# A change to a kernel

A Trainium2 kernel in Tile. Each change is traced through the code before it is run; then its result is given, and at the end why.

## The inputs

From the reference program:

~~~python
D_MODEL = 1024
BATCH = 1
SEQ = 256
DEPTH = 2
BRANCH_WIDTH = 512
N_BRANCH = 3
CHUNK = 128
GLA_CHUNK = 64
SSM_INNER = BRANCH_WIDTH
SSM_HEAD_DIM = 64
SSM_HEADS = SSM_INNER // SSM_HEAD_DIM
SSM_GROUPS = 2
SSM_STATE = 64
SSM_CONV = 4
SSM_CONV_DIM = SSM_INNER + 2 * SSM_GROUPS * SSM_STATE
RET_HEADS = 8
RET_HEAD_DIM = BRANCH_WIDTH // RET_HEADS
RET_DIM = RET_HEADS * RET_HEAD_DIM
ROPE_BASE = 10000.0
GLA_HEADS = 4
GLA_KEY = BRANCH_WIDTH // 2
GLA_VAL = BRANCH_WIDTH
GLA_KEY_HEAD = GLA_KEY // GLA_HEADS
GLA_VAL_HEAD = GLA_VAL // GLA_HEADS
GLA_RANK = 16
GLA_GATE_NORMALIZER = 16.0
D_FF = 2816
FFN_CONV = 3
IN_SIZES = (SSM_INNER, SSM_CONV_DIM, SSM_HEADS,
            RET_DIM, RET_DIM, RET_DIM, RET_DIM,
            GLA_KEY, GLA_KEY, GLA_VAL, GLA_VAL, GLA_RANK,
            N_BRANCH * D_MODEL)
N_IN = 1288 + 2048 + 1552 + 3072
RMS_EPS = 1e-6
GN_EPS = 1e-5
kernel_name = "hybrid_ssd_retention_gla_convffn"
_drawn_inputs = setup_inputs
def setup_inputs(seed: int = 0) -> dict:
    key = jax.random.key(seed)
    ks = jax.random.split(key, 24)
    L, D = DEPTH, D_MODEL
    nrm = lambda k, shape, scale: jax.random.normal(k, shape, jnp.float32) * scale
    gain = lambda k, shape: 1.0 + 0.02 * jax.random.normal(k, shape, jnp.float32)
    dt0 = jnp.exp(jax.random.uniform(ks[5], (L, SSM_HEADS), jnp.float32, math.log(1e-3), math.log(1e-1)))
    return {
        "x": jax.random.normal(ks[0], (BATCH, SEQ, D), jnp.float32),
        "norm_mix_g": gain(ks[1], (L, D)),
        "w_in": nrm(ks[2], (L, D, N_IN), D ** -0.5),
        "ssm_conv_w": nrm(ks[3], (L, SSM_CONV, SSM_CONV_DIM), SSM_CONV ** -0.5),
        "ssm_conv_b": nrm(ks[4], (L, SSM_CONV_DIM), 0.02),
        "ssm_dt_bias": dt0 + jnp.log(-jnp.expm1(-dt0)),
        "ssm_a_log": jnp.log(jax.random.uniform(ks[6], (L, SSM_HEADS), jnp.float32, 1.0, 16.0)),
        "ssm_d": gain(ks[7], (L, SSM_HEADS)),
        "ssm_norm_g": gain(ks[8], (L, SSM_INNER)),
        "ret_norm_g": gain(ks[9], (L, RET_DIM)),
        "gla_w_alpha2": nrm(ks[10], (L, GLA_RANK, GLA_KEY), GLA_RANK ** -0.5),
        "gla_b_alpha": nrm(ks[11], (L, GLA_KEY), 0.02),
        "gla_norm_g": gain(ks[12], (L, GLA_VAL)),
        "w_branch": nrm(ks[13], (L, N_BRANCH, BRANCH_WIDTH, D), BRANCH_WIDTH ** -0.5),
        "b_gate": nrm(ks[14], (L, N_BRANCH, D), 0.02),
        "w_out": nrm(ks[15], (L, D, D), D ** -0.5),
        "norm_ffn_g": gain(ks[16], (L, D)),
        "w_up": nrm(ks[17], (L, D, 2 * D_FF), D ** -0.5),
        "ffn_conv_w": nrm(ks[18], (L, FFN_CONV, 2 * D_FF), FFN_CONV ** -0.5),
        "ffn_conv_b": nrm(ks[19], (L, 2 * D_FF), 0.02),
        "w_down": nrm(ks[20], (L, D_FF, D), D_FF ** -0.5),
        "norm_f_g": gain(ks[21], (D,)),
    }
def setup_inputs(seed=0):
    import zlib
    import numpy as np
    out = dict(_drawn_inputs(seed))
    spreads = {}
    factors = {'ssm_conv_b': 3.016,
     'ssm_d': 5.953,
     'ssm_norm_g': 4.003,
     'ret_norm_g': 6.458,
     'gla_b_alpha': 8.0,
     'gla_norm_g': 6.543,
     'b_gate': 7.423,
     'norm_ffn_g': 2.957,
     'ffn_conv_b': 2.997,
     'norm_f_g': 2.743}
    for name, (base, spread) in spreads.items():
        noise = np.random.default_rng([zlib.crc32(name.encode()), seed]).standard_normal(out[name].shape)
        drawn = base * np.exp(spread * noise) if base else spread * noise
        out[name] = jnp.asarray(drawn.astype(out[name].dtype))
    for name, factor in factors.items():
        out[name] = (out[name] * factor).astype(out[name].dtype)
    return out
~~~

## The kernel

This version passes the check below. Parts that the changes do not touch are left out, as marked.

~~~python
from contextlib import ExitStack
import numpy as np
import concourse.bass as bass
import concourse.tile as tile
from concourse import mybir
from concourse._compat import with_exitstack
F32 = mybir.dt.float32
F32R = mybir.dt.float32r
I32 = mybir.dt.int32
AF = mybir.ActivationFunctionType
ALU = mybir.AluOpType
AX = mybir.AxisListType
PSUM = bass.MemoryType.PSUM
P = 128
D = 1024
T = 256
L = 2
KT = D // P
DFF = 2816
NF = DFF // P
FFN_LAG = 3
DOWN_END = ((3, 0, 0), (2, 0, 0), (3, 0, 1), (2, 0, 1), (3, 1, 0), (2, 1, 0), (1, 0, 0), (1, 0, 1),
            (3, 1, 1), (2, 1, 1), (1, 1, 0), (1, 1, 1))
CLOSE_END = ((3, 0, 0), (2, 0, 0), (3, 1, 0), (2, 1, 0), (4, 0, 1), (3, 0, 1), (1, 0, 0), (1, 1, 0),
             (4, 1, 1), (3, 1, 1), (2, 1, 1), (2, 0, 1), (1, 0, 1), (1, 1, 1))
LOOK = 5
WARM = 5
LATE = (0, 2, 8, 10, 4, 12, 6, 14)
N = (3, 8, 3, 5, 3, 2)
W = (4, 5, 4, 4, 1, 6, 5, 3, 5, 3, 3, 4, 3, 2, 6, 2, 6, 2, 4, 5, 8)
LOG1P_S = 0.5172772839546543
LOG1P = ((-1.2049802447162148, 0.11629285040593651), (0.5220252657911469, 0.2974621813364158),
         (-0.7399953659695312, 0.7266829301594961), (-0.043988158896055944, 0.87599851566743))
C_Z, C_XBC, C_DT, C_RQ, C_RK, C_RV, C_RG = 0, 512, 1280, 1288, 1800, 2312, 2824
C_GQ, C_GK, C_GV, C_GR, C_LR, C_GATE = 3336, 3592, 3848, 4360, 4872, 4888
PO = {}
_at = 0
for _n, _w in (("mix_g", 8), ("ffn_g", 8), ("b_gate", 24), ("conv_w", 24), ("conv_b", 6),
               ("ssm_g", 4), ("ret_g", 4), ("gla_g", 4), ("b_alpha", 2), ("fconv_w", 132), ("fconv_b", 44),
               ("dt_bias", 8), ("a_log", 8), ("ssm_d", 8)):
    PO[_n] = _at
    _at += _w
NP = _at
PIECE = 1024
FIRST = 512
REST = 9
X_AT = 40
NFIRST = 2
RAW_BUFS = 4
W_BUFS = 6
NEG = -1e30
CO_ID, CO_GM, CO_TRI, CO_RST = 0, 128, 256, 384
NC_CONST = 640
def _chunk_plan():
    plan = []
    def tok(*names):
        for name in names:
            plan.extend([(name, 0, 2048), (name, 1, 2048)])
    def gates(b):
        plan.extend([("gate", 4 * b + j, 2048) for j in range(4)])
    def branch(b):
        plan.extend([("branch", 2 * b + j, 2048) for j in range(2)])
    for j in (2, 0, 1):
        plan.append(("xbc", j, 2048))
    plan.append(("small", 0, 512))
    tok("z")
    gates(0)
    tok("rq", "rk", "rv", "rg")
    branch(0)
    plan += [("gq", 0, 2048), ("gk", 0, 2048)]
    tok("gv", "gr")
    for b in (1, 2):
        gates(b)
        branch(b)
    for j in range(4):
        plan.append(("out", j, 2048))
    for j in range(NF):
        plan += [("up", j, 2048)]
        if j >= FFN_LAG:
            plan += [("down", j - FFN_LAG, 1024)]
    plan += [("down", j, 1024) for j in range(NF - FFN_LAG, NF)]
    return plan
PLAN = _chunk_plan()
PIECES = []
PIECE_AT = {}
for _l in range(L):
    for _n, (_kind, _j, _w) in enumerate(PLAN):
        _step = FIRST if _l == 0 and _n < NFIRST else PIECE
        PIECE_AT[_l, _kind, _j] = len(PIECES), _step
        PIECES += [(_l, _n, _o, min(_step, _w - _o)) for _o in range(0, _w, _step)]
@with_exitstack
def hybrid_trunk(ctx: ExitStack, tc: tile.TileContext, xT_in, x_in, wall, par, wa2, cst, phase, dret, fin, out):
    nc = tc.nc
    cpool = ctx.enter_context(tc.tile_pool(name="cpool", bufs=1))
    wpool = ctx.enter_context(tc.tile_pool(name="wpool", bufs=W_BUFS))
    mix = ctx.enter_context(tc.tile_pool(name="mix", bufs=1))
    tmp = ctx.enter_context(tc.tile_pool(name="tmp", bufs=4))
    sm = ctx.enter_context(tc.tile_pool(name="sm", bufs=2))
    ps = ctx.enter_context(tc.tile_pool(name="ps", bufs=4, space=PSUM))
    xt = cpool.tile([P, 2, D], F32, name="xt")
    params = [cpool.tile([P, NP], F32, name=f"par{l}") for l in range(L)]
    cs = cpool.tile([P, NC_CONST], F32, name="cs")
    ident = cs[:, CO_ID:CO_ID + P]
    rst = cs[:, CO_RST:CO_RST + T]
    tri = cs[:, CO_TRI:CO_TRI + P]
    pick_r = cpool.tile([40, 8], F32R, name="pick_r")
    pick = cpool.tile([P, 8], F32, name="pick")
    ones = cpool.tile([P, T], F32, name="ones")
    nc.gpsimd.memset(ones, 1.0)
    gmask = cpool.tile([P, P], I32, name="gmask")
    lb = cpool.tile([P, 4], F32, name="lb")
    for i, (c, _) in enumerate(LOG1P):
        nc.gpsimd.memset(lb[:, i:i + 1], c)
    slots = []
    for i, n in enumerate((KT, KT, 4)):
        h = cpool.tile([P, n, T], F32R, name=f"slot_h{i}")
        lo = cpool.tile([P, n, T], F32R, name=f"slot_l{i}")
        slots.append((h, lo))
    loaded = {}
    before = {}
    def piece(p):
        while len(loaded) < min(p + 1 + LOOK, len(PIECES)):
# ... lines 123 to 126 left out
            raw = wpool.tile([P, PIECE], F32, name="raw", tag="raw", bufs=RAW_BUFS)
            hi = wpool.tile([P, PIECE], F32R, name="whi", tag="whi")
            lo = wpool.tile([P, PIECE], F32R, name="wlo", tag="wlo")
# ... lines 130 to 138 left out
        return loaded[p]
    def weight(l, kind, idx, k, cols):
        o = k * cols
        p, step = PIECE_AT[l, kind, idx]
        c = slice(o % step, o % step + cols)
        return (a[:, c] for a in piece(p + o // step))
    def mm_tile():
        return ps.tile([P, 512], F32, name="mm", tag="mm", bufs=4)
    def mx_tile():
        return ps.tile([P, 512], F32, name="mx", tag="mx", bufs=4)
    def t_main():
        return tmp.tile([P, 512], F32, name="tm", tag="tm", bufs=4)
    def t_mix():
        return tmp.tile([P, 512], F32, name="tx", tag="tx", bufs=4)
    def tok_tile(tag):
        return mix.tile([P, 2, 512], F32, name=tag, tag=tag)
    def two(a):
        return a.rearrange("p (j t) -> p j t", j=2)
    def bc2(r_bc):
        return r_bc.unsqueeze(1).to_broadcast([P, 2, T])
    def chan_steps(l, kind, idx, act, acc, ks, nk=KT, cols=256, width=256, col0=0):
        ah, al = act
        nj = width // P
        for k in ks:
            wh, wl = weight(l, kind, idx, k, cols)
            for j in range(nj):
                c = slice(col0 + j * P, col0 + (j + 1) * P)
                o = acc[:, j * T:(j + 1) * T]
                first, last = k == 0 and j == 0, k == nk - 1 and j == nj - 1
                nc.tensor.matmul(o, lhsT=wh[:, c], rhs=ah[:, k, :], start=first, stop=False)
                nc.tensor.matmul(o, lhsT=wh[:, c], rhs=al[:, k, :], start=False, stop=False)
                nc.tensor.matmul(o, lhsT=wl[:, c], rhs=ah[:, k, :], start=False, stop=last)
    def chan_major(l, kind, idx, act, nk=KT, **more):
        acc = mm_tile()
        for k in range(0, nk, 2):
            chan_steps(l, kind, idx, act, acc, (k, k + 1), nk, **more)
            if k < nk - 2:
                yield
        return acc
    def chan_two(l, kind, idx, act, take):
        acc = [mm_tile() for _ in range(2)]
        for n in LATE:
            i, k = n // 8, n % 8
            chan_steps(l, kind, idx[i], act, acc[i], (k, k + 1))
            if k == KT - 2:
                take(idx[i], acc[i])
            yield
    def narrow(l, act):
        ah, al = act
        acc = mm_tile()
        both = piece(PIECE_AT[l, "small", 0][0])[0].rearrange("p (k c) -> p k c", c=P)
        for k in range(KT):
            def low():
                nc.tensor.matmul(acc[:64, :T], lhsT=both[:, k, :64], rhs=al[:, k, :], start=False, stop=False)
            if k == KT - 1:
                low()
            nc.tensor.matmul(acc[:, :T], lhsT=both[:, k, :], rhs=ah[:, k, :], start=(k == 0), stop=(k == KT - 1))
            if k < KT - 1:
                low()
        return acc
    def tok_major(l, kind, act, half=0):
        ah, al = act
        acc = [mm_tile() for _ in range(2)]
        for k in range(KT):
            wh, wl = weight(l, kind, 2 * half + k // 4, k % 4, 512)
            for t in range(2):
                c = slice(t * P, (t + 1) * P)
                first, last = k == 0, k == KT - 1
                nc.tensor.matmul(acc[t], lhsT=ah[:, k, c], rhs=wh, start=first, stop=False)
                nc.tensor.matmul(acc[t], lhsT=ah[:, k, c], rhs=wl, start=False, stop=False)
                nc.tensor.matmul(acc[t], lhsT=al[:, k, c], rhs=wh, start=False, stop=last)
            if k < KT - 1:
                yield
        return acc
    def rsqrt(src, n, scale, eps):
        v, y, a = (sm.tile([P, 16], F32, name=q, tag=q, bufs=3)[:, :n] for q in ("rs_v", "rs_y", "rs_a"))
        nc.vector.tensor_scalar(v, src, scale, eps, ALU.mult, ALU.add)
        nc.vector.tensor_scalar(y.bitcast(I32), v.bitcast(I32), -0.5, float(0x5F3759DF), ALU.mult, ALU.add)
        for _ in range(3):
            nc.vector.tensor_tensor(a, y, y, ALU.mult)
            nc.vector.scalar_tensor_tensor(a, a, -0.5, v, ALU.mult, ALU.mult)
            nc.vector.scalar_tensor_tensor(y, a, 1.5, y, ALU.add, ALU.mult)
        return y
    def log1p(e, q, p):
        n = e.shape[-1]
        for i, (_, m) in enumerate(LOG1P):
            qi = q[:, (i % 2) * n:(i % 2 + 1) * n]
            nc.scalar.activation(qi, e, AF.Square, scale=LOG1P_S, bias=lb[:, i:i + 1])
            nc.vector.scalar_tensor_tensor(p, qi, m, p if i else e, ALU.add, ALU.mult)
    def split_scaled(h, lo, src, g):
        nc.scalar.activation(h, src, AF.Copy, scale=g)
        nc.vector.scalar_tensor_tensor(lo, src, g, h.bitcast(F32), ALU.mult, ALU.subtract)
    class Norm:
        def __init__(self, g, slot):
            self.g, self.slot = g, slot
            self.r_bc = None
        def spread(self, src):
            r = rsqrt(src, 2, 1.0 / D, 1e-6)
            rh = sm.tile([P, 2], F32, name="rh", tag="rh")
            nc.vector.tensor_scalar(rh, r, 0.5, None, ALU.mult)
            dg = sm.tile([P, T], F32, name="dg", tag="sq1", bufs=1)
            for t in range(2):
                nc.vector.tensor_scalar(dg[:, t * P:(t + 1) * P], ident, r[:, t:t + 1], None, ALU.mult)
            yield self.late
            pb = mx_tile()
            nc.tensor.matmul(pb[:, :T], lhsT=ones[:, :P], rhs=dg, start=True, stop=True)
            r_bc = sm.tile([P, T], F32, name="r_bc", tag="r_bc", bufs=1)
            nc.scalar.copy(r_bc, pb[:, :T])
            self.r, self.rh, self.r_bc = r, rh, r_bc
    class FirstNorm(Norm):
        late = N[1]
        def __init__(self, g, slot):
            super().__init__(g, slot)
            self.acc = sm.tile([P, 512], F32, name="sqacc", tag="sqacc", bufs=1)
            self.x = [mix.tile([P, 4, T], F32, name="x_t", tag=q) for q in ("m_lo", "m_hi")]
        def ahead(self, j):
            o = 2 * (j % 2)
            x = self.x[j // 2][:, o:o + 2, :]
            nc.sync.dma_start(x, xT_in[:, 2 * j:2 * j + 2, :])
            for i in range(2):
                k = 2 * j + i
                split_scaled(self.slot[0][:, k, :], self.slot[1][:, k, :], x[:, i, :], self.g[:, k:k + 1])
        def square(self, j):
            sq = self.acc if j == 0 else t_main()
            o = 2 * (j % 2)
            nc.scalar.activation(two(sq), self.x[j // 2][:, o:o + 2, :], AF.Square)
            if j:
                nc.gpsimd.tensor_tensor(self.acc, self.acc, sq, ALU.add)
        def factor(self):
            s1 = sm.tile([P, T], F32, name="sq1", tag="sq1", bufs=1)
            nc.gpsimd.tensor_tensor(s1, self.acc[:, :T], self.acc[:, T:], ALU.add)
            yield N[0]
            pv = mx_tile()
            for t in range(2):
                nc.tensor.matmul(pv[:, t:t + 1], lhsT=s1[:, t * P:(t + 1) * P], rhs=ones[:, 0:1],
                                 start=(t == 0), stop=(t == 1))
            yield from self.spread(pv[:, 0:2])
    def grow(ss, c, t, acc):
        x = xt[:, t, 512 * c:512 * c + 512]
        nc.vector.tensor_tensor(x, x, acc, ALU.add)
        sq = t_main()
        nc.scalar.activation(sq, x, AF.Square, accum_out=ss[:, 2 * c + t:2 * c + t + 1])
        return x
    class TokNorm(Norm):
        late = N[4]
        def __init__(self, g, slot):
            super().__init__(g, slot)
            self.ss = sm.tile([P, 4], F32, name="xss", tag="xss")
        def add(self, c, t, acc):
            grow(self.ss, c, t, acc)
        def turn(self, c):
            for q in (2 * c, 2 * c + 1):
                pt = mx_tile()
                for j in range(2):
                    for t in range(2):
                        nc.tensor.transpose(pt[:, j * T + t * P:j * T + (t + 1) * P],
                                            xt[:, t, (2 * q + j) * P:(2 * q + j + 1) * P], ident)
                for j in range(2):
                    k = 2 * q + j
                    split_scaled(self.slot[0][:, k, :], self.slot[1][:, k, :], pt[:, j * T:(j + 1) * T],
                                 self.g[:, k:k + 1])
        def turn_late(self, c):
            self.turn(c)
            yield 1
        def factor(self):
            s2 = sm.tile([P, 2], F32, name="xs2", tag="xs2")
            nc.vector.tensor_tensor(s2, self.ss[:, 0:2], self.ss[:, 2:4], ALU.add)
            yield from self.spread(s2)
    class Final:
        def __init__(self):
            self.g = mix.tile([P, D], F32, name="fin_g", tag="m_lo")
            nc.sync.dma_start(self.g, fin)
            self.ss = sm.tile([P, 4], F32, name="xss", tag="xss")
        def add(self, c, t, acc):
            x = grow(self.ss, c, t, acc)
            eng = nc.vector if c == t == 1 else nc.gpsimd
            eng.tensor_tensor(x, x, self.g[:, 512 * c:512 * c + 512], ALU.mult)
        def finish(self, t):
            s1 = sm.tile([P, 1], F32, name="xs1", tag="xs2")
            nc.vector.tensor_tensor(s1, self.ss[:, t:t + 1], self.ss[:, 2 + t:3 + t], ALU.add)
            r = rsqrt(s1, 1, 1.0 / D, 1e-6)
            for c in range(2):
                x = xt[:, t, 512 * c:512 * c + 512]
                if c:
                    nc.vector.tensor_scalar(x, x, r, None, ALU.mult)
                    nc.sync.dma_start(out[:, t, 512 * c:512 * c + 512], x)
                else:
                    nc.scalar.activation(x, x, AF.Copy, scale=r)
                    nc.scalar.dma_start(out[:, t, 512 * c:512 * c + 512], x)
    class Mixers:
        def __init__(self, l, norm):
            self.l, self.norm = l, norm
            self.pr = params[l]
            self.half = sm.tile([P, 54], F32, name="half", tag="half")
            nc.gpsimd.tensor_scalar(self.half[:, 0:30], self.pr[:, PO["conv_w"]:PO["conv_w"] + 30], 0.5, None,
                                    ALU.mult)
            nc.gpsimd.tensor_scalar(self.half[:, 30:54], self.pc("b_gate", 0, 24), 0.5, None, ALU.mult)
            self.aneg = sm.tile([P, 8], F32, name="aneg", tag="aneg")
            nc.scalar.activation(self.aneg, self.pc("a_log", 0, 8), AF.Exp)
            nc.vector.tensor_scalar(self.aneg, self.aneg, -1.0, None, ALU.mult)
            self.wa = mix.tile([P, T], F32, name="wa", tag="wa")
            nc.gpsimd.memset(self.wa, 0.0)
            for o in (32, 96):
                nc.sync.dma_start(self.wa[o:o + 16, :], wa2[l])
            y_h, y_l = slots[1]
            self.y_dst = [(y_h[:, 0:4, :], y_l[:, 0:4, :]), (y_h[:, 4:8, :], y_l[:, 4:8, :]), slots[2]]
        def pc(self, name, i=0, n=1):
            return self.pr[:, PO[name] + i:PO[name] + i + n]
        def take_xbc(self, b, acc):
            half = self.half
            if not hasattr(self, "xbc"):
                self.xbc = mix.tile([P, 6, T], F32, name="xbc", tag="g_work")
            ub = t_main()
            nc.vector.tensor_tensor(two(ub), two(acc), bc2(self.norm.r_bc), ALU.mult)
            for j in range(2):
                ct = 2 * b + j
# ... lines 355 to 360 left out
            th = t_main()
            xf = self.xbc[:, 2 * b:2 * b + 2, :]
            nc.scalar.activation(two(th), xf, AF.Tanh)
            nc.vector.scalar_tensor_tensor(xf, two(th), 1.0, xf, ALU.add, ALU.mult)
        def take_small(self, acc):
            self.small = mix.tile([P, T], F32, name="small", tag="small")
            nc.vector.tensor_tensor(self.small, acc[:, :T], self.norm.r_bc, ALU.mult)
        def take_silu(self, acc, tag):
            w = tok_tile(tag)
            for t in range(2):
                th = t_main()
                nc.scalar.activation(th, acc[t], AF.Tanh, scale=self.norm.rh[:, t:t + 1])
                nc.vector.scalar_tensor_tensor(w[:, t, :], th, 1.0, acc[t], ALU.add, ALU.mult)
            return w
        def take_value(self, acc, tag):
            v = tok_tile(tag)
            for t in range(2):
                nc.scalar.activation(v[:, t, :], acc[t], AF.Copy, scale=self.norm.r[:, t:t + 1])
            return v
        def take_gate(self, blk, acc):
            gt = tmp.tile([P, 512], F32, name="gt", tag="gt", bufs=4)
            nc.vector.tensor_tensor(two(gt), two(acc), bc2(self.norm.r_bc), ALU.mult)
            for i in range(2):
                c = slice(i * T, (i + 1) * T)
                b = 30 + 2 * blk + i
                nc.scalar.activation(gt[:, c], gt[:, c], AF.Tanh, scale=0.5, bias=self.half[:, b:b + 1])
            return gt
        def take_branch(self, b, pair, gt, acc):
            if not hasattr(self, "merged"):
                self.merged = [mix.tile([P, 1024], F32, name=q, tag=q) for q in ("m_lo", "m_hi")]
            m = self.merged[pair // 2][:, 512 * (pair % 2):512 * (pair % 2) + 512]
            if b == 0:
                nc.vector.scalar_tensor_tensor(m, gt, 1.0, acc, ALU.add, ALU.mult)
                return
            nc.vector.scalar_tensor_tensor(gt, gt, 1.0, acc, ALU.add, ALU.mult)
            nc.gpsimd.tensor_tensor(m, m, gt, ALU.add)
            if b == 2:
                mh, ml = (a[:, 2 * pair:2 * pair + 2, :].rearrange("p k t -> p (k t)") for a in slots[0])
                nc.scalar.activation(mh, m, AF.Copy, scale=0.5)
                nc.vector.scalar_tensor_tensor(ml, m, 0.5, mh.bitcast(F32), ALU.mult, ALU.subtract)
        def branch_operand(self, y, g, dst):
            h, lo = dst
            for c2 in range(2):
                pt = mx_tile()
                for j in range(2):
                    for t in range(2):
                        c = (2 * c2 + j) * P
                        nc.tensor.transpose(pt[:, j * T + t * P:j * T + (t + 1) * P], y[t][:, c:c + P], ident)
                for j in range(2):
                    ct = 2 * c2 + j
                    split_scaled(h[:, ct, :], lo[:, ct, :], pt[:, j * T:(j + 1) * T], self.pc(g, ct))
                yield 1
        def scan_out(self, py, h2, st, v):
            for t in range(2):
                for j in range(2):
                    h = 2 * h2 + j
                    o = py[t][:, 64 * h:64 * h + 64]
                    hv = slice(64 * h, 64 * h + 64)
                    nc.tensor.matmul(o, lhsT=st[:, j, t * P:(t + 1) * P], rhs=v[:, 0, hv], start=(h == 0),
                                     stop=(h == 7 and t == 0))
                    if t:
                        nc.tensor.matmul(o, lhsT=st[:, j, 256:384], rhs=v[:, 1, hv], start=False, stop=(h == 7))
        def grouped(self, rows, groups, rs, t):
            g3 = rows.rearrange("p (g d) -> p g d", g=groups)
            nc.vector.tensor_tensor(g3, g3, rs[:, t * groups:(t + 1) * groups].unsqueeze(2)
                                    .to_broadcast([P, groups, 512 // groups]), ALU.mult)
        def ssm(self):
# ... lines 428 to 433 left out
            u, e, dt, da = (sm.tile([P, 16], F32, name=q, tag=q, bufs=1) for q in ("u", "e", "dt", "da"))
            ncum = sm.tile([P, 2, 40], F32, name="nc", tag="nc", bufs=1)
            nc.gpsimd.memset(ncum, 0.0)
            lq = sm.tile([P, 32], F32, name="lq", tag="lq", bufs=1)
# ... lines 438 to 473 left out
            def decay(h2):
                dec = mix.tile([P, 2, 384], F32, name="dec", tag="st", bufs=2)
# ... lines 476 to 491 left out
            def score(g):
                c = slice(64 * g, 64 * g + 64)
                pt = mx_tile()
                nc.tensor.matmul(pt[:, 0:256], lhsT=xbc[c, 4, 0:P], rhs=xbc[c, 5, :], start=True, stop=False)
                nc.tensor.matmul(pt[:, 256:384], lhsT=xbc[c, 4, P:T], rhs=xbc[c, 5, P:T], start=False, stop=True)
                return pt
            def masked(dec, sc):
                nc.vector.tensor_tensor(dec, dec, sc[:, :384].unsqueeze(1).to_broadcast([P, 2, 384]), ALU.mult)
# ... lines 500 to 520 left out
            ss = sm.tile([P, 16], F32, name="ss", tag="ss")
# ... lines 522 to 534 left out
        def phases(self):
            self.rot = tok_tile("r_a")[:, 0, :]
            nc.sync.dma_start(self.rot, phase)
        def take_rotary(self, a, b, tag):
# ... lines 539 to 542 left out
            qT = mix.tile([P, 4, T], F32, name=tag, tag=tag)
            setattr(self, tag, qT)
            heads = qT.rearrange("p (i b) t -> p i b t", b=2)
            for f in range(2):
                q = tmp.tile([P, 512], F32, name="q", tag="q", bufs=2)
                s = tmp.tile([P, 512], F32, name="s", tag="s", bufs=2)
# ... lines 549 to 554 left out
        def take_rv(self, acc):
            rv = self.rv = self.take_value(acc, "r_b")
            mean = sm.tile([P, 16], F32, name="mean", tag="mean", bufs=1)
            rv3 = rv.rearrange("p t (h d) -> p (t h) d", h=8)
            nc.vector.tensor_reduce(mean, rv3, AX.X, ALU.add)
            nc.vector.tensor_scalar(mean, mean, 1.0 / 64, None, ALU.mult)
            nc.gpsimd.tensor_tensor(rv3, rv3, mean.unsqueeze(2).to_broadcast([P, 16, 64]), ALU.subtract)
        def ret(self):
            qT, kT, rv = self.r_c, self.r_d, self.rv
            def decays(h2):
                st = mix.tile([P, 2, 384], F32, name="st", tag="st", bufs=2)
                nc.sync.dma_start(st, dret[:, 2 * h2:2 * h2 + 2, :])
                return st
            def score(h2, st):
                for j in range(2):
                    c = slice(64 * j, 64 * j + 64)
                    pt = mx_tile()
                    nc.tensor.matmul(pt[:, 0:256], lhsT=kT[c, h2, 0:P], rhs=qT[c, h2, :], start=True, stop=False)
                    nc.tensor.matmul(pt[:, 256:384], lhsT=kT[c, h2, P:T], rhs=qT[c, h2, P:T], start=False, stop=True)
                    nc.vector.tensor_tensor(st[:, j, :], st[:, j, :], pt[:, :384], ALU.mult)
# ... lines 575 to 595 left out
            ss = sm.tile([P, 16], F32, name="ss", tag="ss")
# ... lines 597 to 608 left out
        def take_gqk(self, i, acc):
            if not hasattr(self, "gqk"):
                self.gqk = tok_tile("sg_c")
            nc.vector.scalar_tensor_tensor(two(self.gqk[:, i, :]), two(acc), (0.125, 1.0)[i], bc2(self.norm.r_bc), ALU.mult,
                                           ALU.mult)
        def alpha(self):
            work = mix.tile([P, 3, 512], F32, name="gla_work", tag="g_work")
            la, lp, cm = self.work = [work[:, i, :] for i in range(3)]
            pa = mx_tile()
            for ct in range(2):
                nc.tensor.matmul(pa[:, ct * T:(ct + 1) * T], lhsT=self.wa[:, ct * P:(ct + 1) * P],
                                 rhs=self.small, start=(ct == 0), stop=(ct == 1))
            ea = t_mix()
            for ct in range(2):
                c = slice(ct * T, (ct + 1) * T)
                nc.scalar.activation(ea[:, c], pa[:, c], AF.Abs, bias=self.pc("b_alpha", ct))
                nc.vector.tensor_scalar(la[:, c], pa[:, c], self.pc("b_alpha", ct), 0.0, ALU.add, ALU.min)
            nc.scalar.activation(ea, ea, AF.Exp, scale=-1.0)
            eq = mix.tile([P, 2, 512], F32, name="eq", tag="sg_d")
            log1p(ea, eq.rearrange("p a b -> p (a b)"), lp)
            nc.vector.tensor_tensor(la, la, lp, ALU.subtract)
            for ct in range(2):
                c = slice(ct * T, (ct + 1) * T)
                nc.vector.tensor_tensor_scan(cm[:, c], rst, la[:, c], 0.0, ALU.mult, ALU.add)
            yield 1
        def gla(self):
# ... lines 635 to 647 left out
            cdec = sm.tile([P, 8], F32, name="cdec", tag="cdec", bufs=1)
            nc.scalar.activation(cdec.unsqueeze(2), last, AF.Exp, scale=1.0 / 16)
            sg = mix.tile([P, 2, 4, P], F32, name="sg", tag="r_d")
# ... lines 651 to 675 left out
            state = mix.tile([P, 3, 2, P], F32, name="state", tag="r_c")
# ... lines 677 to 695 left out
            ss = sm.tile([P, 16], F32, name="ss", tag="ss")
            def heads(a, j):
                return a.rearrange("p (c j d) -> p c j d", c=2, j=2)[:, :, j, :]
# ... lines 699 to 725 left out
    tasks = []
    def spawn(gen, wait=0):
        tasks.append([gen, wait])
        return tasks[-1]
    def advance(task):
        try:
            task[1] = next(task[0])
        except StopIteration:
            tasks.remove(task)
    def finish(task):
        while task in tasks:
            advance(task)
    def layer(l, norm):
        mx = Mixers(l, norm)
        x_act = slots[0]
        if l:
            spawn(norm.turn_late(1), N[5])
        factor = spawn(norm.factor(), N[2] if l else N[3])
        def take(b, acc):
            finish(factor)
            mx.take_xbc(b, acc)
        yield from chan_two(l, "xbc", (2, 0), x_act, take)
        acc = yield from chan_major(l, "xbc", 1, x_act)
        mx.take_xbc(1, acc)
        yield
        mx.take_small(narrow(l, x_act))
        ssm = spawn(mx.ssm(), 1)
        yield
        acc = yield from tok_major(l, "z", x_act)
        mx.wz = mx.take_silu(acc, "sg_b")
        yield
        def gates(b):
            gts = []
            for j in range(4):
                acc = yield from chan_major(l, "gate", 4 * b + j, x_act)
                gts.append(mx.take_gate(4 * b + j, acc))
                yield
            return gts
        def branch(b, gts):
            for pair in range(4):
                acc = yield from chan_major(l, "branch", 2 * b + pair // 2, mx.y_dst[b], nk=4, cols=512,
                                            col0=256 * (pair % 2))
                mx.take_branch(b, pair, gts[pair], acc)
                yield
        gts = yield from gates(0)
        mx.phases()
        for kind, tag in (("rq", "r_c"), ("rk", "r_d")):
            a = yield from chan_major(l, kind, 0, x_act)
            yield
            b = yield from chan_major(l, kind, 1, x_act)
            mx.take_rotary(a, b, tag)
            yield
        acc = yield from tok_major(l, "rv", x_act)
        mx.take_rv(acc)
        yield
        finish(ssm)
        ret = spawn(mx.ret(), 1)
        acc = yield from tok_major(l, "rg", x_act)
        mx.wr = mx.take_silu(acc, "r_a")
        yield
        spawn(mx.alpha())
        yield from branch(0, gts)
        for i, kind in enumerate(("gq", "gk")):
            acc = yield from chan_major(l, kind, 0, x_act)
            mx.take_gqk(i, acc)
            yield
        finish(ret)
        gla = spawn(mx.gla())
        acc = yield from tok_major(l, "gv", x_act)
        mx.gv = mx.take_value(acc, "sg_d")
        yield
        acc = yield from tok_major(l, "gr", x_act)
        mx.wg = mx.take_silu(acc, "sg_b")
        yield
        gts = yield from gates(1)
        yield from branch(1, gts)
        gts = yield from gates(2)
        finish(gla)
        yield from branch(2, gts)
        norm = TokNorm(mx.pc("ffn_g", 0, 8), slots[1])
        for c in range(2):
            acc = yield from tok_major(l, "out", slots[0], c)
            for t in range(2):
                norm.add(c, t, acc[t])
            spawn(norm.turn_late(c), N[5])
            if c == 0:
                yield
        fx = slots[1]
        ah, al = slots[2]
        dacc = []
        def activate(j, acc):
            ub = t_main()
            nc.vector.tensor_tensor(two(ub), two(acc), bc2(norm.r_bc), ALU.mult)
            cv = t_main()
            for i in range(2):
                ct = j + NF * i
                u, a = ub[:, i * T:(i + 1) * T], cv[:, i * T:(i + 1) * T]
                nc.scalar.activation(a, u, AF.Identity, scale=mx.pc("fconv_w", 3 * ct + 2), bias=mx.pc("fconv_b", ct))
                for d in (1, 2):
                    nc.vector.scalar_tensor_tensor(a[:, d:], u[:, :T - d], mx.pc("fconv_w", 3 * ct + 2 - d),
                                                   a[:, d:], ALU.mult, ALU.add)
            nc.scalar.activation(cv[:, :T], cv[:, :T], AF.Silu)
            nc.vector.tensor_tensor(cv[:, :T], cv[:, :T], cv[:, T:], ALU.mult)
            nc.scalar.copy(ah[:, j % 4, :], cv[:, :T])
            nc.vector.tensor_tensor(al[:, j % 4, :], cv[:, :T], ah[:, j % 4, :].bitcast(F32), ALU.subtract)
        def add_down(k, c, t, first, last):
            wh, wl = (a[:, 512 * c:512 * c + 512] for a in weight(l, "down", k, 0, D))
            o, a, tok = dacc[2 * c + t], k % 4, slice(t * P, (t + 1) * P)
            nc.tensor.matmul(o, lhsT=ah[:, a, tok], rhs=wh, start=first, stop=False)
            nc.tensor.matmul(o, lhsT=ah[:, a, tok], rhs=wl, start=False, stop=False)
            nc.tensor.matmul(o, lhsT=al[:, a, tok], rhs=wh, start=False, stop=last)
# ... lines 837 to 839 left out
        def take(j, acc):
            finish(factor)
            activate(j, acc)
# ... lines 843 to 865 left out
        norm = FirstNorm(params[0][:, PO["mix_g"]:PO["mix_g"] + 8], slots[0])
# ... lines 867 to 869 left out
        def rest_ahead():
            nc.sync.dma_start(cs, cst)
            nc.vector.tensor_copy(gmask, cs[:, CO_GM:CO_GM + P])
            for o, p, n in ((pick_r, 32, 40), (pick, 64, P)):
                nc.vector.tensor_tensor(o, ident[:n, :8], ident[:n, p:p + 8], ALU.add)
            for j in range(4):
                norm.square(j)
            for l in range(1, L):
                nc.sync.dma_start(params[l], par[l])
        before.update({q + 1: lambda j=q: norm.ahead(j) for q in range(4)})
        before[X_AT] = lambda: nc.sync.dma_start(xt, x_in)
        before[REST] = rest_ahead
# ... lines 882 to 885 left out
    for _ in stream():
        for task in list(tasks):
            task[1] -= 1
            if task[1] <= 0 and task in tasks:
                advance(task)
def _lay_weights(i):
    wall = np.zeros((len(PIECES), P, PIECE), np.float32)
    starts = {"z": C_Z, "rv": C_RV, "rg": C_RG, "gv": C_GV, "gr": C_GR}
    def put(l, kind, j, w):
        k = w.shape[0] // P
        w = w.reshape(k, P, -1).transpose(1, 0, 2).reshape(P, -1)
        p, step = PIECE_AT[l, kind, j]
        for o in range(0, w.shape[1], step):
            wall[p + o // step, :, :min(step, w.shape[1] - o)] = w[:, o:o + step]
    for l in range(L):
        w_in = i["w_in"][l]
        for kind, j, _ in PLAN:
            if kind in starts:
                put(l, kind, j, w_in[512 * j:512 * j + 512, starts[kind]:starts[kind] + 512])
            elif kind in ("xbc", "gq", "gk", "gate"):
                c = {"xbc": C_XBC, "gq": C_GQ, "gk": C_GK, "gate": C_GATE}[kind] + 256 * j
                put(l, kind, j, w_in[:, c:c + 256])
            elif kind in ("rq", "rk"):
                c = C_RQ if kind == "rq" else C_RK
                put(l, kind, j, w_in[:, c:c + 512].reshape(D, 8, 2, 32)[:, :, j].reshape(D, 256))
            elif kind == "small":
                w = np.zeros((D, 64), np.float32)
                w[:, 0:8] = w_in[:, C_DT:C_DT + 8]
                w[:, 32:48] = w_in[:, C_LR:C_LR + 16]
                put(l, kind, j, w)
            elif kind == "branch":
                put(l, kind, j, i["w_branch"][l, j // 2][:, 512 * (j % 2):512 * (j % 2) + 512])
            elif kind == "out":
                put(l, kind, j, i["w_out"][l][512 * (j % 2):512 * (j % 2) + 512, 512 * (j // 2):512 * (j // 2) + 512])
            elif kind == "up":
                w = i["w_up"][l]
                put(l, kind, j, np.concatenate([w[:, P * j:P * j + P], w[:, DFF + P * j:DFF + P * j + P]], 1))
            else:
                put(l, kind, j, i["w_down"][l][P * j:P * j + P])
    return wall
def _lay_params(i):
    par = np.zeros((L, P, NP), np.float32)
    def put(l, name, a):
        par[l, :a.shape[0], PO[name]:PO[name] + a.shape[1]] = a
    def cols(v):
        return v.reshape(-1, P).T
    for l in range(L):
        put(l, "mix_g", cols(i["norm_mix_g"][l]))
        put(l, "ffn_g", cols(i["norm_ffn_g"][l]))
        put(l, "b_gate", cols(i["b_gate"][l].reshape(-1)))
        put(l, "conv_w", i["ssm_conv_w"][l].reshape(4, 6, P).transpose(2, 1, 0).reshape(P, 24))
        put(l, "conv_b", cols(i["ssm_conv_b"][l]))
        put(l, "ssm_g", cols(i["ssm_norm_g"][l]))
        put(l, "ret_g", cols(i["ret_norm_g"][l]))
        put(l, "gla_g", cols(i["gla_norm_g"][l]))
        put(l, "b_alpha", cols(i["gla_b_alpha"][l]))
        put(l, "fconv_w", i["ffn_conv_w"][l].reshape(3, 2 * NF, P).transpose(2, 1, 0).reshape(P, 6 * NF))
        put(l, "fconv_b", cols(i["ffn_conv_b"][l]))
        for name, key in (("dt_bias", "ssm_dt_bias"), ("a_log", "ssm_a_log"), ("ssm_d", "ssm_d")):
            put(l, name, np.broadcast_to(i[key][l].reshape(1, 8), (P, 8)))
    return par
def _constants():
    c = np.zeros((P, NC_CONST), np.float32)
    c[:, CO_ID:CO_ID + P] = np.eye(P)
    half = 32
    inv = (10000.0 ** (-np.arange(half, dtype=np.float32) / half)).astype(np.float32)
    ang = np.arange(T, dtype=np.float32)[:, None] * inv[None, :]
    tabs = [np.tile(f(ang.astype(np.float64)).astype(np.float32).T, (4, 1)) for f in (np.cos, np.sin)]
    s, t = np.arange(P)[:, None], np.arange(P)[None, :]
    c[:, CO_GM:CO_GM + P] = (s <= t) & (s // 64 == t // 64)
    c[:, CO_TRI:CO_TRI + P] = s <= t
# ... lines 957 to 960 left out
    for h in range(8):
        d[:, h, 0:256] = np.where(tt >= s, np.exp(np.maximum(tt - s, 0) * lg[h]), 0.0)
        d[:, h, 256:384] = np.where(t >= s, np.exp(np.maximum(t - s, 0) * lg[h]), 0.0)
    return c, np.concatenate(tabs, 1), (d * 64 ** -0.5).astype(np.float32)
def kernel(**inputs):
    import concourse.bacc as _bacc
    from concourse.bass_utils import run_bass_kernel_spmd as _run
    i = {k: np.asarray(v) for k, v in inputs.items()}
    cst, phase, dret = _constants()
    arrays = {
        "x_t": np.ascontiguousarray(i["x"].reshape(T, KT, P).transpose(2, 1, 0)),
        "x_tok": np.ascontiguousarray(i["x"].reshape(2, P, D).transpose(1, 0, 2)),
        "w_all": _lay_weights(i),
        "params": _lay_params(i),
        "w_alpha2": np.ascontiguousarray(i["gla_w_alpha2"]),
        "consts": cst,
        "phases": phase,
        "ret_decay": dret,
        "fin_g": np.ascontiguousarray(np.broadcast_to(i["norm_f_g"].reshape(1, D), (P, D))),
    }
    nc = _bacc.Bacc("TRN2", target_bir_lowering=False, num_devices=1)
    args = [nc.dram_tensor(n, a.shape, F32, kind="ExternalInput").ap() for n, a in arrays.items()]
    args.append(nc.dram_tensor("out_0_dram", (P, 2, D), F32, kind="ExternalOutput").ap())
    with tile.TileContext(nc) as tc:
        hybrid_trunk(tc, *args)
    r = _run(nc, [arrays], core_ids=[0])
    got = r.results[0]["out_0_dram"]
    return np.ascontiguousarray(got.transpose(1, 0, 2).reshape(1, T, D))
~~~

## The check

Each version is built for the chip and then run in the instruction-level simulator with its race detector on. The run must end, and the outputs must be finite and agree with the reference within bounds. A version can fail by a data race, a semaphore race, a deadlock, NaN or inf, wrong values, a read of memory that it has not written, or a refusal by the build. The simulator fills memory that was never written with NaN and refuses most reads of bytes that still belong to an earlier tile. Tile gives a tile its slot at its first write; tiles of one tag take their slots in the order in which the code first writes them, while other ready work may be reordered; a deadlock over slots is found when the kernel is built.

## Change 1, to the kernel above

~~~diff
--- before.py
+++ after.py
@@ -27,6 +27,7 @@
 WARM = 5
 LATE = (0, 2, 8, 10, 4, 12, 6, 14)
 N = (3, 8, 3, 5, 3, 2)
+M = (6, 2)
 W = (4, 5, 4, 4, 1, 6, 5, 3, 5, 3, 3, 4, 3, 2, 6, 2, 6, 2, 4, 5, 8)
 LOG1P_S = 0.5172772839546543
 LOG1P = ((-1.2049802447162148, 0.11629285040593651), (0.5220252657911469, 0.2974621813364158),
@@ -35,7 +36,7 @@
 C_GQ, C_GK, C_GV, C_GR, C_LR, C_GATE = 3336, 3592, 3848, 4360, 4872, 4888
 PO = {}
 _at = 0
-for _n, _w in (("mix_g", 8), ("ffn_g", 8), ("b_gate", 24), ("conv_w", 24), ("conv_b", 6),
+for _n, _w in (("mix_g", 8), ("ffn_g", 8), ("conv_w", 24), ("conv_b", 6),
                ("ssm_g", 4), ("ret_g", 4), ("gla_g", 4), ("b_alpha", 2), ("fconv_w", 132), ("fconv_b", 44),
                ("dt_bias", 8), ("a_log", 8), ("ssm_d", 8)):
     PO[_n] = _at
@@ -69,9 +70,11 @@
     branch(0)
     plan += [("gq", 0, 2048), ("gk", 0, 2048)]
     tok("gv", "gr")
-    for b in (1, 2):
-        gates(b)
-        branch(b)
+    gates(1)
+    branch(1)
+    for h in range(2):
+        plan.extend([("gate", 8 + 2 * h + j, 2048) for j in range(2)])
+        plan.append(("branch", 4 + h, 2048))
     for j in range(4):
         plan.append(("out", j, 2048))
     for j in range(NF):
@@ -89,7 +92,7 @@
         PIECE_AT[_l, _kind, _j] = len(PIECES), _step
         PIECES += [(_l, _n, _o, min(_step, _w - _o)) for _o in range(0, _w, _step)]
 @with_exitstack
-def hybrid_trunk(ctx: ExitStack, tc: tile.TileContext, xT_in, x_in, wall, par, wa2, cst, phase, dret, fin, out):
+def hybrid_trunk(ctx: ExitStack, tc: tile.TileContext, xT_in, x_in, wall, par, wa2, cst, phase, dret, fin, gbias, out):
     nc = tc.nc
     cpool = ctx.enter_context(tc.tile_pool(name="cpool", bufs=1))
     wpool = ctx.enter_context(tc.tile_pool(name="wpool", bufs=W_BUFS))
@@ -196,18 +199,18 @@
             if k < KT - 1:
                 low()
         return acc
-    def tok_major(l, kind, act, half=0):
+    def tok_major(l, kind, act, chunk=0, nk=KT):
         ah, al = act
         acc = [mm_tile() for _ in range(2)]
-        for k in range(KT):
-            wh, wl = weight(l, kind, 2 * half + k // 4, k % 4, 512)
+        for k in range(nk):
+            wh, wl = weight(l, kind, chunk + k // 4, k % 4, 512)
             for t in range(2):
                 c = slice(t * P, (t + 1) * P)
-                first, last = k == 0, k == KT - 1
+                first, last = k == 0, k == nk - 1
                 nc.tensor.matmul(acc[t], lhsT=ah[:, k, c], rhs=wh, start=first, stop=False)
                 nc.tensor.matmul(acc[t], lhsT=ah[:, k, c], rhs=wl, start=False, stop=False)
                 nc.tensor.matmul(acc[t], lhsT=al[:, k, c], rhs=wh, start=False, stop=last)
-            if k < KT - 1:
+            if k < nk - 1:
                 yield
         return acc
     def rsqrt(src, n, scale, eps):
@@ -249,7 +252,7 @@
         late = N[1]
         def __init__(self, g, slot):
             super().__init__(g, slot)
-            self.acc = sm.tile([P, 512], F32, name="sqacc", tag="sqacc", bufs=1)
+            self.acc = mix.tile([P, 512], F32, name="sqacc", tag="st", bufs=2)
             self.x = [mix.tile([P, 4, T], F32, name="x_t", tag=q) for q in ("m_lo", "m_hi")]
         def ahead(self, j):
             o = 2 * (j % 2)
@@ -329,10 +332,9 @@
         def __init__(self, l, norm):
             self.l, self.norm = l, norm
             self.pr = params[l]
-            self.half = sm.tile([P, 54], F32, name="half", tag="half")
+            self.half = sm.tile([P, 30], F32, name="half", tag="half")
             nc.gpsimd.tensor_scalar(self.half[:, 0:30], self.pr[:, PO["conv_w"]:PO["conv_w"] + 30], 0.5, None,
                                     ALU.mult)
-            nc.gpsimd.tensor_scalar(self.half[:, 30:54], self.pc("b_gate", 0, 24), 0.5, None, ALU.mult)
             self.aneg = sm.tile([P, 8], F32, name="aneg", tag="aneg")
             nc.scalar.activation(self.aneg, self.pc("a_log", 0, 8), AF.Exp)
             nc.vector.tensor_scalar(self.aneg, self.aneg, -1.0, None, ALU.mult)
@@ -377,27 +379,39 @@
             for t in range(2):
                 nc.scalar.activation(v[:, t, :], acc[t], AF.Copy, scale=self.norm.r[:, t:t + 1])
             return v
-        def take_gate(self, blk, acc):
-            gt = tmp.tile([P, 512], F32, name="gt", tag="gt", bufs=4)
-            nc.vector.tensor_tensor(two(gt), two(acc), bc2(self.norm.r_bc), ALU.mult)
-            for i in range(2):
-                c = slice(i * T, (i + 1) * T)
-                b = 30 + 2 * blk + i
-                nc.scalar.activation(gt[:, c], gt[:, c], AF.Tanh, scale=0.5, bias=self.half[:, b:b + 1])
-            return gt
-        def take_branch(self, b, pair, gt, acc):
+        def take_gate(self, b, h, acc):
+            bias = mix.tile([P, 512], F32, name="gate_b", tag="gate_b")
+            nc.sync.dma_start(bias, gbias[self.l, b, :, 512 * h:512 * h + 512])
+            gts = []
+            for t in range(2):
+                gt = tmp.tile([P, 512], F32, name="gt", tag="gt", bufs=4)
+                nc.vector.scalar_tensor_tensor(gt, acc[t], self.norm.r[:, t:t + 1], bias, ALU.mult, ALU.add)
+                nc.scalar.activation(gt, gt, AF.Tanh, scale=0.5)
+                gts.append(gt)
+            return gts
+        def take_branch(self, b, h, gts, acc):
             if not hasattr(self, "merged"):
-                self.merged = [mix.tile([P, 1024], F32, name=q, tag=q) for q in ("m_lo", "m_hi")]
-            m = self.merged[pair // 2][:, 512 * (pair % 2):512 * (pair % 2) + 512]
-            if b == 0:
-                nc.vector.scalar_tensor_tensor(m, gt, 1.0, acc, ALU.add, ALU.mult)
-                return
-            nc.vector.scalar_tensor_tensor(gt, gt, 1.0, acc, ALU.add, ALU.mult)
-            nc.gpsimd.tensor_tensor(m, m, gt, ALU.add)
-            if b == 2:
-                mh, ml = (a[:, 2 * pair:2 * pair + 2, :].rearrange("p k t -> p (k t)") for a in slots[0])
-                nc.scalar.activation(mh, m, AF.Copy, scale=0.5)
-                nc.vector.scalar_tensor_tensor(ml, m, 0.5, mh.bitcast(F32), ALU.mult, ALU.subtract)
+                self.merged = [mix.tile([P, D], F32, name=q, tag=q) for q in ("m_lo", "m_hi")]
+            for t in range(2):
+                m = self.merged[t][:, 512 * h:512 * h + 512]
+                nc.vector.scalar_tensor_tensor(gts[t] if b else m, gts[t], 1.0, acc[t], ALU.add, ALU.mult)
+            for t in range(2):
+                m = self.merged[t][:, 512 * h:512 * h + 512]
+                if b:
+                    eng = nc.vector if b == 2 and h == 1 and t == 0 else nc.gpsimd
+                    eng.tensor_tensor(m, m, gts[t], ALU.add)
+        def turn(self, h, wait):
+            yield wait
+            for q in (2 * h, 2 * h + 1):
+                pt = mx_tile()
+                for j in range(2):
+                    for t in range(2):
+                        c = (2 * q + j) * P
+                        nc.tensor.transpose(pt[:, j * T + t * P:j * T + (t + 1) * P], self.merged[t][:, c:c + P], ident)
+                mh, ml = (a[:, 2 * q:2 * q + 2, :].rearrange("p k t -> p (k t)") for a in slots[0])
+                nc.scalar.activation(mh, pt, AF.Copy, scale=0.5)
+                nc.vector.scalar_tensor_tensor(ml, pt, 0.5, mh.bitcast(F32), ALU.mult, ALU.subtract)
+                yield 1
         def branch_operand(self, y, g, dst):
             h, lo = dst
             for c2 in range(2):
@@ -754,19 +768,22 @@
         acc = yield from tok_major(l, "z", x_act)
         mx.wz = mx.take_silu(acc, "sg_b")
         yield
+        def gate(b, h):
+            acc = yield from tok_major(l, "gate", x_act, 4 * b + 2 * h)
+            gts = mx.take_gate(b, h, acc)
+            yield
+            return gts
+        def branch(b, h, gts):
+            acc = yield from tok_major(l, "branch", mx.y_dst[b], 2 * b + h, 4)
+            mx.take_branch(b, h, gts, acc)
+            yield
         def gates(b):
-            gts = []
-            for j in range(4):
-                acc = yield from chan_major(l, "gate", 4 * b + j, x_act)
-                gts.append(mx.take_gate(4 * b + j, acc))
-                yield
-            return gts
-        def branch(b, gts):
-            for pair in range(4):
-                acc = yield from chan_major(l, "branch", 2 * b + pair // 2, mx.y_dst[b], nk=4, cols=512,
-                                            col0=256 * (pair % 2))
-                mx.take_branch(b, pair, gts[pair], acc)
-                yield
+            lo = yield from gate(b, 0)
+            hi = yield from gate(b, 1)
+            return lo, hi
+        def branches(b, gts):
+            for h in range(2):
+                yield from branch(b, h, gts[h])
         gts = yield from gates(0)
         mx.phases()
         for kind, tag in (("rq", "r_c"), ("rk", "r_d")):
@@ -784,7 +801,7 @@
         mx.wr = mx.take_silu(acc, "r_a")
         yield
         spawn(mx.alpha())
-        yield from branch(0, gts)
+        yield from branches(0, gts)
         for i, kind in enumerate(("gq", "gk")):
             acc = yield from chan_major(l, kind, 0, x_act)
             mx.take_gqk(i, acc)
@@ -798,13 +815,17 @@
         mx.wg = mx.take_silu(acc, "sg_b")
         yield
         gts = yield from gates(1)
-        yield from branch(1, gts)
-        gts = yield from gates(2)
+        yield from branches(1, gts)
+        gts = yield from gate(2, 0)
         finish(gla)
-        yield from branch(2, gts)
+        yield from branch(2, 0, gts)
+        spawn(mx.turn(0, M[0]))
+        gts = yield from gate(2, 1)
+        yield from branch(2, 1, gts)
+        spawn(mx.turn(1, M[1]))
         norm = TokNorm(mx.pc("ffn_g", 0, 8), slots[1])
         for c in range(2):
-            acc = yield from tok_major(l, "out", slots[0], c)
+            acc = yield from tok_major(l, "out", slots[0], 2 * c)
             for t in range(2):
                 norm.add(c, t, acc[t])
             spawn(norm.turn_late(c), N[5])
@@ -902,8 +923,11 @@
         for kind, j, _ in PLAN:
             if kind in starts:
                 put(l, kind, j, w_in[512 * j:512 * j + 512, starts[kind]:starts[kind] + 512])
-            elif kind in ("xbc", "gq", "gk", "gate"):
-                c = {"xbc": C_XBC, "gq": C_GQ, "gk": C_GK, "gate": C_GATE}[kind] + 256 * j
+            elif kind == "gate":
+                c = C_GATE + 512 * (j // 2)
+                put(l, kind, j, w_in[512 * (j % 2):512 * (j % 2) + 512, c:c + 512])
+            elif kind in ("xbc", "gq", "gk"):
+                c = {"xbc": C_XBC, "gq": C_GQ, "gk": C_GK}[kind] + 256 * j
                 put(l, kind, j, w_in[:, c:c + 256])
             elif kind in ("rq", "rk"):
                 c = C_RQ if kind == "rq" else C_RK
@@ -932,7 +956,6 @@
     for l in range(L):
         put(l, "mix_g", cols(i["norm_mix_g"][l]))
         put(l, "ffn_g", cols(i["norm_ffn_g"][l]))
-        put(l, "b_gate", cols(i["b_gate"][l].reshape(-1)))
         put(l, "conv_w", i["ssm_conv_w"][l].reshape(4, 6, P).transpose(2, 1, 0).reshape(P, 24))
         put(l, "conv_b", cols(i["ssm_conv_b"][l]))
         put(l, "ssm_g", cols(i["ssm_norm_g"][l]))
@@ -977,6 +1000,7 @@
         "phases": phase,
         "ret_decay": dret,
         "fin_g": np.ascontiguousarray(np.broadcast_to(i["norm_f_g"].reshape(1, D), (P, D))),
+        "gate_b": np.ascontiguousarray(np.broadcast_to(i["b_gate"].reshape(L, 3, 1, D), (L, 3, P, D))),
     }
     nc = _bacc.Bacc("TRN2", target_bir_lowering=False, num_devices=1)
     args = [nc.dram_tensor(n, a.shape, F32, kind="ExternalInput").ap() for n, a in arrays.items()]
~~~

### Trace

1. The hunks in diff order.
- `M = (6, 2)`: waits for the two `turn` tasks.
- `PO` loses `b_gate`, so `NP` shrinks by 24.
- Plan: gate 8, 9, branch 4, gate 10, 11, branch 5.
- New argument `gbias` before `out`.
- `tok_major` takes `chunk` and `nk`; tag `mm`.
- `FirstNorm.acc` moves to `mix`, tag `st`, bufs 2.
- `half` goes from 54 to 30 columns; one GpSimd op is removed.
- `take_gate` becomes token-major: new tag `gate_b`, tag `gt`, reads `norm.r`.
- `take_branch`: `merged[t]` is token-major, tags `m_lo`, `m_hi`.
- New `Mixers.turn`: tag `mx`, writes `slots[0]`.
- `layer`: new `gate`, `branch`, `gates`, `branches`, two spawns; `out` chunk `2 * c`.
- Host side: gate weight layout, `b_gate` put removed, `gate_b` array added.

2. Left-out lines. The bodies of `piece`, `stream`, `ssm`, `ret`, `gla`, `take_xbc` and the end of `layer` are partly left out; the steps rest on the printed lines.

3. Do the weights match their reads? `gate(b, h)` uses chunk `4b + 2h + k // 4`. For j = 4b+2h+i, `j // 2` = 2b+h gives column `C_GATE + 1024b + 512h`, and the rows are `512 * i`. With b=2, h=1, k=5 the chunk is 11, columns C_GATE+2560 onward, sub-block `k % 4` = 1, rows 640..767, which is `ah[:, 5]`. The last column is 4888+3072 = 7960 = `N_IN`. Branch chunk 2b+h holds `w_branch[b][:, 512h:]` as 4 blocks of 512, read with `nk=4`. For `out`, `2 * c + k // 4` equals the old index. All three line up.

4. Is the piece stream consumed in plan order? Calls run gates 4..7, branches 2, 3, then gate 8, 9, branch 4, gate 10, 11, branch 5, out 0..3, which is the new plan. Offsets `k * 512` visit the two 1024-wide pieces once, ascending. In these calls at most the current piece plus `LOOK` = 5 are loaded, against `W_BUFS = 6`.

5. Arguments and parameters. The order of `arrays` is `fin_g`, `gate_b`, then the output, matching `fin, gbias, out`. `gbias[l, b, :, 512h:512h+512]` is [128, 512] with contiguous rows. `conv_w` (24) and `conv_b` (6) stay adjacent, so `half[:, 0:30]` is filled whole. The only printed reader of columns 30..53 was the old `take_gate`, which is gone.

6. Arithmetic. Old gate: tanh(0.5·acc·r + 0.5·b). New gate: `gt = acc[t] * r[:, t] + bias`, then `Tanh, scale=0.5`, the same value. `r[:, t]` holds the factor of token t·128+p, and partitions of `acc[t]` are those tokens through `lhsT=ah[:, k, c]`. For b=0, `m = (gt + 1) * acc` is written for h=0,1 and t=0,1, covering both [128, 1024] tiles before any add. For b=1,2 the product goes to `gts[t]` and is added to `m`. `turn` applies the 0.5 once.

7. Legality. Each new `scalar_tensor_tensor` has one PSUM tensor input (`acc[t]` or `pt`); the Trainium skill, "PSUM — Partial Sum Buffer", allows VectorE at most one. The GpSimd add touches `m` and `gts[t]`, both SBUF. The four fp32 transposes fill columns 0..511 of one bank, disjointly. ScalarE and VectorE both read `pt`, but `ml` reads `mh`, so the VectorE op depends on the ScalarE op and the bank is not shared in time.

8. Does `turn(0)` overwrite `slots[0]` while `gate(2, 1)` still needs `x_act`? Dependencies follow trace order, so the yields are counted. The task spawns with wait 0.
- After k=0, yield 1: the counter is -1, the task advances and `yield wait` sets 6.
- After k=1..5: the counter goes 5, 4, 3, 2, 1.
- After k=6: the counter is 0, and q=0 writes blocks 0, 1.
- k=7 has no yield; after `take_gate`, yield 8 runs q=1, writing blocks 2, 3.

Blocks 0..3 were read at k=0..3, all traced earlier, and blocks 4..7 stay intact for k=7. `merged[t][:, 0:512]` was completed in `branch(2, 0)` before the spawn. Closed by `M[0] = 6`.

9. Does `out` read blocks 4..7 before `turn(1)` writes them? A late write would leave `x_act` there and give wrong values. The spawn follows `branch(2, 1)`.
- After out k=0: the counter is set to 2.
- After k=1: 1.
- After k=2: 0, and q=2 writes blocks 4, 5 from channels 512..767.
- After k=3: q=3 writes blocks 6, 7.
- k=4 then reads block 4.

Every write is traced ahead of its reader; block 4 has one yield to spare. Blocks 0..3 came from step 8. Layout: `pt[:, j*T + t*P]` puts channel block 2q+j at `(k t)` offset j·256 + token, as `mh` expects.

10. Tag `gt`, 4 slots. `gates(0)` holds 4 until `branches(0)`; `gates(1)` holds 4, freed by `branches(1)`; each `gate(2, h)` takes 2 after that. The peak is 4. Tag `gate_b`, one slot: for the slot, each DMA waits only on two VectorE reads traced earlier, whose inputs do not need the later DMA.

11. Tags `mm` and `mx`. Each `tok_major` takes 2 of 4 `mm` banks and its consumer follows immediately. `turn` takes one `mx` bank per q and frees it in the same step. `finish(gla)` precedes both `turn(0)` and the read of `y_dst[2]` in `branch(2, 0)`. `y_dst[0]` and `y_dst[1]` stay behind `finish(ssm)` and `finish(ret)`.

12. Longer life of `norm.r`, tag `rs_y`, 3 slots. Its last read moves from the `gv` take to `take_gate(2, 1)`, past the end of `gla`. Could an `rsqrt` in `gla` wait on that slot while `branch(2, 0)` waits on `gla`? A slot is given at first write from the free ones. `ssm` and `ret` are finished before `gla` is spawned, so their tiles are freed without needing `gate(2, 1)`, and `r` pins one slot of three. The number of `rsqrt` results live at once inside `gla` is in left-out lines; up to two fit.

13. `acc` on tag `st`. It needs 2048 bytes in a 3072-byte slot, with the same `bufs=2`. The first write is `norm.square(0)` in `rest_ahead` at piece 9. The third `LATE` entry (n=8) touches piece 4 and loads up to piece 9, before `factor` starts at yield 5. The last read is the `s1` add, and `finish(factor)` precedes `spawn(mx.ssm())`, so the slot frees without depending on `dec`.

14. Space and `m_lo`/`m_hi`. Removing `sqacc` saves 2048 bytes and `gate_b` adds 2048; `half` and `params` shrink, so the total falls. `merged` keeps 4096 bytes per tile. Its last readers are now the `turn(1)` transposes, traced by out k=3 of c=0. The `Final()` call that reuses `m_lo` is left out.

15. Weighing. No printed line gives a fault. The riskiest new access is `out` k=4 reading `slots[0]` block 4, closed by `spawn(mx.turn(1, M[1]))` with `M[1] = 2`, which traces the write after k=2. The residual risk is a slot deadlock on `rs_y` through unseen `gla` lines. The version is expected to pass.

Verdict before the run: it passes the check (chance of passing: 85 in 100).

### Result

The version passed the check.

## Why change 1 passed

A near version was refused by the build:

~~~text
ValueError: Not enough space for pool "tmp" with 32 kb per partition, max_allocated=0 in MemoryType.SB. There was 31.6875 kb per partition left
  Pool allocated at kernel.py:100
  line 1011, in kernel: hybrid_trunk(tc, *args)
~~~

From that version to this one:

~~~diff
--- before.py
+++ after.py
@@ -253,5 +253,5 @@
         def __init__(self, g, slot):
             super().__init__(g, slot)
-            self.acc = sm.tile([P, 512], F32, name="sqacc", tag="sqacc", bufs=1)
+            self.acc = mix.tile([P, 512], F32, name="sqacc", tag="st", bufs=2)
             self.x = [mix.tile([P, 4, T], F32, name="x_t", tag=q) for q in ("m_lo", "m_hi")]
         def ahead(self, j):
@@ -381,12 +381,10 @@
             return v
         def take_gate(self, b, h, acc):
-            if h == 0:
-                self.gate_b = mix.tile([P, D], F32, name="gate_b", tag="gate_b", bufs=2)
-                nc.sync.dma_start(self.gate_b, gbias[self.l, b])
+            bias = mix.tile([P, 512], F32, name="gate_b", tag="gate_b")
+            nc.sync.dma_start(bias, gbias[self.l, b, :, 512 * h:512 * h + 512])
             gts = []
             for t in range(2):
                 gt = tmp.tile([P, 512], F32, name="gt", tag="gt", bufs=4)
-                nc.vector.scalar_tensor_tensor(gt, acc[t], self.norm.r[:, t:t + 1],
-                                               self.gate_b[:, 512 * h:512 * h + 512], ALU.mult, ALU.add)
+                nc.vector.scalar_tensor_tensor(gt, acc[t], self.norm.r[:, t:t + 1], bias, ALU.mult, ALU.add)
                 nc.scalar.activation(gt, gt, AF.Tanh, scale=0.5)
                 gts.append(gt)
~~~

SBUF space was the tightest point, and the message sets the rule: a pool that exceeds the bytes left per partition is refused at build. `tmp` needs 32768 bytes (`tm`, `tx`, `gt` at 4×2048; `q`, `s` at 2×2048). The near version had 31.6875 kb = 32448 left, 320 short. There `gate_b` was `[P, D]` with `bufs=2`, 8192 bytes in `mix`, which is opened before `tmp`.

The line that fixes it is `bias = mix.tile([P, 512], F32, name="gate_b", tag="gate_b")`: one 2048-byte slot, 6144 less. That leaves 38592, and 5824 after `tmp`. One slot suffices because, for the slot, each DMA waits only for the two VectorE reads of the previous bias.

Moving `sqacc` to tag `st` costs nothing in `mix` (2048 bytes in a 3072-byte slot) and takes 2048 out of `sm`. The other printed `sm` tiles come to about 4 KB, so with `sqacc` kept, `sm` would likely exceed 5824 (not run).

The other risk is `turn` overwriting `slots[0]`, where dependencies follow the code's trace order. `M = (6, 2)` puts the writes of blocks 0..3 after their reads in `gate(2, 1)`, and the write of block 4 after `out` k=2, ahead of its read at k=4.

On a chip. No chip run of this version is shown, and a pass in the simulator leaves that open.

The trace in hindsight. Steps 8, 9 and 14 decided it. The yield counts recount correctly, and step 14's balance (2048 out, 2048 in, `half` and `params` smaller) holds against the passing kernel. Step 14 did not see how thin the margin was, and step 15 ranked space below ordering; the near version shows a wider `gate_b` overflowing by 320 bytes.

Steps 8 and 9 assumed the left-out `stream` passes each yield through; step 13 assumed `piece` runs `before[REST]` on loading piece 9; steps 12 and 14 left `gla` and `Final()` open. The result settles that `rs_y`, `st` and `m_lo` cause no slot deadlock at build.

To carry over. When a change turns a per-partition parameter column into a broadcast tile in a kernel whose SBUF is nearly full, count bytes × `bufs` for the new tag against what is freed. Check whether half-width single-slot loads or sharing an existing tag's larger slot keeps every pool within the space left.
